# A change to a kernel

A Trainium2 kernel in Tile. Each change is traced through the code before it is run; then its result is given, and at the end why.

## The inputs

From the reference program:

~~~python
D_MODEL = 1024
BATCH = 1
SEQ = 1024
DEPTH = 2
DEC_BATCH = 8
DEC_SEQ = 4
PAST_LEN = 4096
PAGE_SIZE = 128
F32 = jnp.float32
HEAD_DIM = 64
ROT_DIM = HEAD_DIM // 4
ROPE_THETA = 500000.0
BLOCK = 128
A_Q_HEADS = 8
A_KV_HEADS = 2
A_GROUP = A_Q_HEADS // A_KV_HEADS
A_WINDOW = 128
B_DILATIONS = ((128, 1), (512, 4), (2048, 16))
N_B_GROUPS = 3
B_Q_HEADS = 8
B_KV_HEADS = 2
B_GROUP = B_Q_HEADS // B_KV_HEADS
A_QW = A_Q_HEADS * HEAD_DIM
A_KW = A_KV_HEADS * HEAD_DIM
B_QW = N_B_GROUPS * B_Q_HEADS * HEAD_DIM
B_KW = N_B_GROUPS * B_KV_HEADS * HEAD_DIM
MIX0 = A_QW + B_Q_HEADS * HEAD_DIM
IN0 = A_QW + 2 * A_KW + B_QW + 2 * B_KW + MIX0
C_HEADS = 4
C_HEAD_DIM = 256
MIX1 = C_HEADS * C_HEAD_DIM
IN1 = 5 * MIX1 + 2 * C_HEADS
CHUNK = 128
DN_ALPHA = (2 * DEPTH) ** 0.25
DN_BETA = (8 * DEPTH) ** -0.25
LN_EPS = 1e-5
MH_EPS = 1e-6
NEG_INF = -1e30
N_EVEN = (DEPTH + 1) // 2
N_ODD = DEPTH // 2
kernel_name = 'hybrid_swa_dilated_mlstm_deepnorm_step'
~~~

The reference program's inputs, by name, type and shape:

~~~text
x_prompt: float32 [1, 1024, 1024]
x_sample: float32 [8, 4, 1024]
cache_a_kv: float32 [1, 8, 128, 2, 2, 64]
cache_b0_kv: float32 [1, 8, 128, 2, 2, 64]
cache_b1_kv: float32 [1, 8, 512, 2, 2, 64]
cache_b2_kv: float32 [1, 8, 2048, 2, 2, 64]
state_c_mem: float32 [1, 8, 4, 256, 256]
state_c_norm: float32 [1, 8, 4, 256]
state_c_max: float32 [1, 8, 4]
w_in0: float32 [1, 1024, 4096]
sinks0: float32 [1, 8]
w_out0: float32 [1, 1024, 1024]
w_in1: float32 [1, 1024, 5128]
b_gates1: float32 [1, 8]
mh_norm1: float32 [1, 1024]
w_out1: float32 [1, 1024, 1024]
ln_g: float32 [2, 1024]
ln_b: float32 [2, 1024]
~~~

## The kernel

This version passes the check below. Parts that the changes do not touch are left out, as marked.

~~~python
import numpy as np
import concourse.bass as bass
from concourse import mybir
F32 = mybir.dt.float32
F32R = mybir.dt.float32r
AF = mybir.ActivationFunctionType
OP = mybir.AluOpType
AX = mybir.AxisListType
PSUM = bass.MemoryType.PSUM
DRAM = bass.MemoryType.DRAM
TP, TS, T = 1024, 32, 1056
CH = ((0, 384), (384, 384), (768, 288))
DIL = (1, 1, 4, 16)
ROWS = (128, 128, 512, 2048)
CACHES = ('cache_a_kv', 'cache_b0_kv', 'cache_b1_kv', 'cache_b2_kv')
ALPHA = 4 ** 0.25
LN_EPS, MH_EPS = 1e-5, 1e-6
# ... lines 18 to 23 stand in the diff
    def load(self, out, in_):
        return self.nc.sync.dma_start(out, in_)
    def hi(self, out, in_, scale=1.0):
        return self.nc.scalar.activation(out, in_, AF.Copy, scale=scale)
    def lo(self, out, in_, hi, scale=1.0):
        if scale == 1.0:
            return self.nc.vector.tensor_tensor(out, in_, f(hi), OP.subtract)
        return self.nc.vector.scalar_tensor_tensor(out, in_, scale, f(hi), op0=OP.mult, op1=OP.subtract)
    def wtile(self, src):
        raw = self.wraw.tile([128, 1024], F32, tag="wraw", name="wr")
        self.load(raw, src.rearrange("p k c -> p (k c)"))
        wh = self.wsp.tile([128, 8, 128], F32R, tag="wh", name="wh")
        wl = self.wsp.tile([128, 8, 128], F32R, tag="wl", name="wl")
# ... lines 37 to 46 stand in the diff
                nc.tensor.matmul(ps[:, :n], wh[:, k, :], xh[:, k, :n], start=k == 0, stop=False)
# ... lines 48 to 57 stand in the diff
        t2 = self.tmp.tile([128, 384], F32, tag="rt2", name="rt2")
        cs = self.tmp.tile([128, 2, 384], F32, tag="rcs", name="rcs")
        self.load(cs[:, :, :n], self.A['rope'][:, :, t0:t0 + n])
        nc.vector.tensor_tensor(t1[:, :n], ps, cs[:, 0, :n], OP.mult)
        nc.vector.tensor_tensor(t2[0:64, :n], ps[64:128], cs[64:128, 1, :n], OP.mult)
        nc.vector.tensor_tensor(t2[64:128, :n], ps[0:64], cs[0:64, 1, :n], OP.mult)
        nc.vector.tensor_tensor(dst, t1[:, :n], t2[:, :n], OP.add)
    def proj_q(self, g):
        nc = self.nc
        dil = DIL[g]
        QH, QL, QS = self.QH[g], self.QL[g], self.QS[g]
        for j in range(4):
            sh = self.stage.tile([128, T], F32R, tag="sh", name="sh")
            sl = self.stage.tile([128, T], F32R, tag="sl", name="sl")
            qs = self.stage.tile([128, TS], F32, tag="qs", name="qs")
            def evac(c, t0, n, ps):
                src = ps
                if j == 3:
                    rr = self.tmp.tile([128, 384], F32, tag="rr", name="rr")
                    self.rope(rr[:, :n], ps, t0, n)
                    src = rr[:, :n]
                if c == 2:
                    nc.scalar.activation(qs, src[:, 256:288], AF.Copy, scale=0.125)
                    n = 256
                a, b = t0 // dil, (t0 + n) // dil
                def pv(ap):
                    if dil == 1:
                        return ap[:, t0:t0 + n]
                    return ap[:, :TP].rearrange("p (r n) -> p n r", r=dil)[:, a:b, :]
                s = src[:, :n]
                if dil > 1:
# ... lines 89 to 95 stand in the diff
            self.load(QS[r0:r0 + 128, :], qs)
    def proj_kv(self):
        nc, A, O = self.nc, self.A, self.O
# ... lines 99 to 111 stand in the diff
                self.lo(sl[:, :TP], KF[:, j, :TP], sh[:, :TP])
                r0 = 128 * ((j + 1) % 4)
# ... lines 114 to 136 stand in the diff
                for j in range(4):
                    sl_ = 128 * ((j + 1) % 4)
                    nc.tensor.transpose(tk[:m, sl_:sl_ + 128], KF[:, j, 128 * i:128 * i + m], self.ident)
                nc.scalar.activation(KV[:m, 0, :].rearrange("p (h d) -> p d h", h=8),
                                     tk[:m].rearrange("p (d h) -> p d h", h=8), AF.Copy)
                if i < 8:
                    vh = kt.tile([128, 512], F32R, tag="vh", name="vh")
                    vl = kt.tile([128, 512], F32R, tag="vl", name="vl")
# ... lines 145 to 160 left out
        Q1 = self.qp.tile([128, 4, 512], F32R, tag="Q1", name="Q1")
# ... lines 162 to 167 left out
        Q2 = self.qp.tile([65, 4, 512], F32R, tag="Q2", name="Q2")
# ... lines 169 to 176 left out
        src = self.KH.rearrange("(d h) t -> h d t", h=8)[2 * g + kv]
        K1 = self.kp.tile([128, TP], F32R, tag="K1", name="K1")
# ... lines 179 to 190 left out
        src = self.KL.rearrange("(d h) t -> h d t", h=8)[2 * g + kv]
        K2 = self.kp.tile([65, TP], F32R, tag="K2", name="K2")
# ... lines 193 to 221 left out
    def blocks(self, g, qb):
        prev = (g in (0, 1) and qb > 0) or (g == 2 and qb % 2 == 1)
        return ([(qb - 1, 1)] if prev else []) + [(qb, 0)]
    def stats(self, g, kv, hf, Q1, K1, ST):
# ... lines 226 to 235 stand in the diff
                    h = 2 * hp + u
                    q0 = 128 * (qb % 4)
                    nc.tensor.matmul(st[:, u, :], Q1[:, h, q0:q0 + 128], K1[:, w0:w0 + 256], start=True, stop=True)
# ... lines 239 to 246 stand in the diff
        nc.tensor.transpose(tr[:32, :128], ST, self.ident)
        NM = self.sm.tile([32, 128], F32R, tag="NM", name="NM")
        nc.scalar.activation(NM, tr[:32, :128], AF.Copy, scale=-1.0)
        self.load(dst.rearrange("h (b q) -> (h b) q", q=128), f(NM))
    def scores(self, g, kv, hf, Q1, Q2, K1, K2, V, emit):
        nc = self.nc
        for qb in range(4 * hf, 4 * hf + 4):
            q0 = 128 * (qb % 4)
            bl = self.blocks(g, qb)
            av = self.pp.tile([66, 512], F32, tag="av", name="av")
            for bi, (kb, kind) in enumerate(bl):
                sc = self.pp.tile([128, 512], F32, tag="sc", name="sc")
# ... lines 259 to 277 left out
                self.hi(ph, p)
                self.lo(pl, p, ph)
                first, last = bi == 0, bi == len(bl) - 1
                nc.tensor.matmul(av, V[0][:, kb, :], ph, start=first, stop=False)
# ... lines 282 to 287 stand in the diff
        if g == 2:
            r, hf = qb // 2, qb % 2
            return OD.rearrange("p h (n r) -> p h n r", r=4)[:, :, 128 * hf:128 * hf + 128, r]
        return OD.rearrange("p h (n r) -> p h r n", r=16)[:, :, 2 * qb:2 * qb + 2, :]
# ... lines 292 to 295 left out
    def finish(self, OD, ty, kv, sink_nm=None):
# ... lines 297 to 310 left out
    def attn_a(self, kv):
        nc = self.nc
        K1, K2, V = self.k1_load(0, kv), self.k2_load(0, kv), self.v_load(0, kv)
        ST = self.sm.tile([128, 32], F32, tag="ST", name="ST")
# ... lines 315 to 321 stand in the diff
        OD = self.odp.tile([65, 4, TP], F32, tag="OD", name="OD")
        def emit(qb, av):
# ... lines 324 to 337 stand in the diff
        nrt = self.odp.tile([4, 3, TP], F32R, tag="OD", name="nr")
        nr = [nrt[:, i, :] for i in range(3)]
        for i in range(3):
            self.load(f(nr[i]), self.NMB[kv][i])
        c = nr[0]
        for i, dil in ((1, 4), (2, 16)):
            v = nr[i].rearrange("p (r n) -> p n r", r=dil)
            cv = c.rearrange("p (n r) -> p n r", r=dil)
            nc.vector.tensor_tensor(cv, f(cv), f(v), OP.min)
        for i, dil in ((1, 4), (2, 16)):
            v = nr[i].rearrange("p (r n) -> p n r", r=dil)
            cv = c.rearrange("p (n r) -> p n r", r=dil)
            nc.vector.tensor_copy(v, f(cv))
        for i in range(3):
            self.load(self.CM[kv][i], f(nr[i]))
    def attn_b(self, kv):
        nc = self.nc
        OD = self.odp.tile([65, 4, TP], F32, tag="OD", name="OD")
        for gi, g in enumerate((1, 2, 3)):
            K1, K2, V = self.k1_load(g, kv), self.k2_load(g, kv), self.v_load(g, kv)
            def emit(qb, av, g=g):
                o = self.od_view(OD, g, qb)
                a = self.av_view(av[0:65], g)
                if g == 1:
                    nc.vector.tensor_copy(o, a)
                elif g == 2:
                    nc.vector.tensor_tensor(o, a, o, OP.add)
                else:
                    for s in range(2):
                        nc.vector.tensor_tensor(o[:, :, s, :], a[:, :, s, :], o[:, :, s, :], OP.add)
# ... lines 368 to 374 stand in the diff
        sz = self.stage.tile([128, T], F32, tag="sh", name="sz")
        def evac(c, t0, n, ps):
# ... lines 377 to 383 stand in the diff
        QS = sp.tile([128, 8, 32], F32, tag="QS", name="QS")
        nc.gpsimd.memset(QS, 0.0)
        KS = sp.tile([128, 32], F32, tag="KS", name="KS")
        for kv in range(2):
# ... lines 388 to 391 left out
        sT = self.pp.tile([128, 512], F32, tag="sc", name="sT")
        so = sT[:, 0:256].rearrange("p (h t) -> p h t", h=8)
        if g < 2:
            KT = st.tile([128, 8, 128], F32, tag="KT", name="KT")
# ... lines 396 to 400 left out
                KT = st.tile([128, 2, 4, 128], F32, tag="KT", name="KT")
# ... lines 402 to 410 left out
        tr = self.pp.tile([128, 2, 256], F32, tag="tr", name="trs")
# ... lines 412 to 415 left out
        mk = self.masks[:, 0 if g < 2 else 1, :]
# ... lines 417 to 426 left out
        nc, A = self.nc, self.A
        for c in range(2):
            nc.vector.tensor_scalar(sM[:, c, :], sM[:, c, :], rec[:, c:c + 1], None, op0=OP.mult)
        pT = self.pp.tile([128, 512], F32, tag="sc", name="pT")
# ... lines 431 to 441 left out
            VC = st.tile([128, 8, 128], F32, tag="KT", name="VC")
# ... lines 443 to 448 left out
                VC = st.tile([128, 2, 4, 128], F32, tag="KT", name="VC")
# ... lines 450 to 457 left out
        for kv in range(2):
# ... lines 459 to 461 left out
    def sample_attn(self):
        nc = self.nc
        with self.tc.tile_pool(name="smp", bufs=1) as sp, self.tc.tile_pool(name="smt", bufs=4) as st:
# ... lines 465 to 504 left out
        st = self.sm2.tile([128, 2, 6], F32, tag="lst", name="lst")
# ... lines 506 to 528 left out
        kv, h4 = h // 4, h % 4
# ... lines 530 to 540 left out
        for c, (t0, n) in enumerate(CH):
            self.hi(M[c][0][:, j, :n], z[:, t0:t0 + n], 0.5)
            self.lo(M[c][1][:, j, :n], z[:, t0:t0 + n], M[c][0][:, j, :n], 0.5)
    def load_wo(self, src, wp):
        wh, wl = [], []
        for k in range(8):
            raw = self.wraw.tile([128, 1024], F32, tag="wraw", name="wr")
            self.load(raw, src[:, k, :])
            h = wp.tile([128, 1024], F32R, tag=f"oh{k}", name="oh")
            l = wp.tile([128, 1024], F32R, tag=f"ol{k}", name="ol")
            self.hi(h, raw)
            self.lo(l, raw, h)
            wh.append(h)
            wl.append(l)
        return wh, wl
    def out_proj(self, M, W, xres, lnp, consume):
        nc = self.nc
        wh, wl = W
        with self.tc.tile_pool(name="lnp", bufs=2) as lp:
            for i in range(9):
                m = 128 if i < 8 else 32
                c, off = i // 3, 128 * (i % 3)
                mh, ml = M[c]
                xr = lp.tile([128, 1024], F32, tag="xr", name="xr")
                self.load(xr[:m], xres[128 * i:128 * i + m])
                r = lp.tile([128, 1024], F32, tag="r", name="r")
                for n in range(2):
                    ps = self.pp.tile([128, 512], F32, tag="pj", name="py")
                    ns = slice(512 * n, 512 * n + 512)
                    for k in range(8):
                        nc.tensor.matmul(ps[:m], mh[:, k, off:off + m], wh[k][:, ns], start=k == 0, stop=False)
                        nc.tensor.matmul(ps[:m], ml[:, k, off:off + m], wh[k][:, ns], start=False, stop=False)
                        nc.tensor.matmul(ps[:m], mh[:, k, off:off + m], wl[k][:, ns], start=False, stop=k == 7)
                    nc.vector.scalar_tensor_tensor(r[:m, ns], xr[:m, ns], ALPHA, ps[:m], op0=OP.mult, op1=OP.add)
                y = xr
                self.layer_norm(m, i, r, lnp[:, 0, :], lnp[:, 1, :], y, lp)
                consume(i, m, y)
    def layer0(self):
        nc, tc, A, O = self.nc, self.tc, self.A, self.O
# ... lines 580 to 591 left out
        self.FD = [[dt(f"FD{t}{i}", [4, TP]) for i in range(2)] for t in range(2)]
        self.SZ = [dt(f"SZ{j}", [128, T]) for j in range(8)]
        self.X1 = dt("X1", [T, 1024])
        self.VS = self.cst.tile([32, 512], F32, name="VSs")
# ... lines 596 to 631 stand in the diff
        M = [(self.xp.tile([128, 8, n], F32R, tag=f"xh{c}", name=f"mh{c}"),
              self.xp.tile([128, 8, n], F32R, tag=f"xl{c}", name=f"ml{c}")) for c, (t0, n) in enumerate(CH)]
        with tc.tile_pool(name="wo", bufs=1) as wp:
            W = self.load_wo(A['wo0'], wp)
            with tc.tile_pool(name="mp", bufs=1) as self.mp:
                for j in range(8):
                    self.merge0(j, M)
            with tc.tile_pool(name="lnc", bufs=1) as lc:
                lnp = lc.tile([128, 2, 1024], F32, name="lnp")
                self.load(lnp, A['ln'][0].partition_broadcast(128))
                tags = (("x2", self.x2p), ("0", self.xp), ("1", self.xp))
                self.XT1 = []
                def consume(i, m, y):
                    self.load(self.X1[128 * i:128 * i + m], y[:m])
                    c, off = i // 3, 128 * (i % 3)
                    if i % 3 == 0:
                        tg, pool = tags[c]
                        self.XT1.append(tuple(pool.tile([128, 8, CH[c][1]], F32R, tag=f"x{u}{tg}", name=f"x1{u}{c}")
                                              for u in "hl"))
                    xh, xl = self.XT1[c]
                    for hf in range(2):
                        tr = self.pp.tile([128, 4, 128], F32, tag="tr", name="trx")
                        for k in range(4):
                            kk = 4 * hf + k
                            nc.tensor.transpose(tr[:, k, :m], y[:m, 128 * kk:128 * kk + 128], self.ident[:m, :m])
                        ks = slice(4 * hf, 4 * hf + 4)
                        self.hi(xh[:, ks, off:off + m], tr[:, :, :m])
                        self.lo(xl[:, ks, off:off + m], tr[:, :, :m], xh[:, ks, off:off + m])
                self.out_proj(M, W, A['xtok'], lnp, consume)
    def gates(self):
        nc, tc, A, O = self.nc, self.tc, self.A, self.O
        dp = self.dram
        GR = self.GR = dp.tile([2, 4, T], F32, name="GR")
        DCd = dp.tile([4, 16], F32, name="DCd")
        with tc.tile_pool(name="gt", bufs=1) as gp:
# ... lines 667 to 680 left out
                ps = self.pp.tile([128, 512], F32, tag="pj", name="pg")
# ... lines 682 to 729 left out
            tr = self.pp.tile([128, 512], F32, tag="tr", name="trg")
# ... lines 731 to 743 left out
    def token_tail(self, h, i, m, num, so, em, mixf, SZ, t0):
# ... lines 745 to 751 left out
        t = self.ms.tile([128, 256], F32, tag="ht", name="ht")
        nc.vector.scalar_tensor_tensor(t[:m], so[:m], 1.0, num[:m, 0:256], op0=OP.add, op1=OP.mult)
        st = self.ms.tile([128, 6], F32, tag="hst", name="hst")
# ... lines 755 to 758 left out
        nc.vector.tensor_scalar(mv[:m, 1:2], mv[:m, 1:2], c, c, op0=OP.mult, op1=OP.mult)
        rs, nb = self.rstd(m, mv, MH_EPS, "h")
        nc.vector.tensor_scalar(w[:m, 2:3], rs[:m], c, None, op0=OP.mult)
        nc.scalar.activation(t[:m], t[:m], AF.Identity, scale=w[:m, 2:3], bias=nb[:m])
# ... lines 763 to 803 stand in the diff
            self.load(raw, A['w1vo'][h][:, k:k + 2, :].rearrange("p k c -> p (k c)"))
            vh = self.vo.tile([128, 2, 512], F32R, tag="voh", name="voh")
            vl = self.vo.tile([128, 2, 512], F32R, tag="vol", name="vol")
# ... lines 807 to 815 stand in the diff
            xh, xl = self.XT1[c]
            ps = self.pp.tile([128, 512], F32, tag="pj", name="pvo")
            for k in range(8):
                vh, vl = wv[k // 2][0][:, k % 2, :], wv[k // 2][1][:, k % 2, :]
                nc.tensor.matmul(ps[:m], xh[:, k, off:off + m], vh, start=k == 0, stop=False)
                nc.tensor.matmul(ps[:m], xl[:, k, off:off + m], vh, start=False, stop=False)
                nc.tensor.matmul(ps[:m], xh[:, k, off:off + m], vl, start=False, stop=k == 7)
            V = self.ms.tile([128, 258], F32, tag="V", name="V")
            nc.gpsimd.memset(V[:, 256:258], 1.0)
# ... lines 825 to 835 stand in the diff
            kw = self.ms.tile([128, 256], F32, tag="kw", name="kw")
            nc.scalar.activation(kw[:m], tk[:m, 0:256], AF.Copy, scale=self.TM[:m, i, 4 + h:5 + h])
            num = self.pp.tile([128, 512], F32, tag="av", name="num")
            nc.tensor.matmul(num[:m, 0:257], SP[:m, :m], V[:m, 0:257], start=True, stop=i == 0)
# ... lines 840 to 846 stand in the diff
                    if i == 0:
                        nc.vector.tensor_copy(C[:, k, 0:257], U[:, 0:257])
                    else:
                        nc.vector.scalar_tensor_tensor(C[:, k, 0:257], C[:, k, 0:257], self.DC[:, h, i:i + 1],
                                                       U[:, 0:257], op0=OP.mult, op1=OP.add)
                if i == 7:
                    self.load(O['cmemp'][h].rearrange("(k p) v -> p k v", p=128), C[:, :, 0:256])
                    nc.vector.tensor_copy(self.NC[:, 64 + 2 * h:66 + 2 * h], C[:, :, 256])
            else:
                QP = self.ms.tile([128, 2, 9, 32], F32, tag="QP", name="QP", bufs=1)
# ... lines 857 to 885 stand in the diff
        with tc.tile_pool(name="l1c", bufs=1) as lc:
            self.TM = lc.tile([128, 9, 12], F32, name="TM")
            self.DC = lc.tile([128, 4, 16], F32, name="DC")
            self.NC = lc.tile([128, 72], F32, name="NC")
            self.mhg = lc.tile([128, 8], F32, name="mhg")
            self.load(self.mhg, A['mhg'])
            self.caus = lc.tile([128, 160], F32, name="caus")
            self.load(self.caus, A['caus'])
            self.seqm = lc.tile([32, 8], F32, name="seqm")
            self.load(self.seqm, A['seqm'])
            self.nT = lc.tile([128, 8, 4, 2], F32, name="nT")
# ... lines 897 to 906 stand in the diff
            nc.vector.tensor_copy(NR, tr[:72, 0:128])
            self.load(O['cnorms'].rearrange("s h (k p) -> (s h k) p", p=128), NR[0:64])
            self.load(O['cnormp'].rearrange("h (k p) -> (h k) p", p=128), NR[64:72])
    def out1(self):
        nc, tc, A, O = self.nc, self.tc, self.A, self.O
# ... lines 912 to 914 left out
        with tc.tile_pool(name="wo1", bufs=1) as wp:
# ... lines 916 to 925 left out
            with tc.tile_pool(name="lnc1", bufs=1) as lc:
# ... lines 927 to 931 left out
    def shift_caches(self):
        for g in range(4):
            R = ROWS[g]
            for s in range(8):
                n = (R - 4) * 256 // 16
                src = self.A[CACHES[g]][s, 4:R].rearrange("r c -> (r c)").rearrange("(a n) -> a n", n=n)
                dst = self.O['kvs'][g][s, 0:R - 4].rearrange("r k c -> (r k c)").rearrange("(a n) -> a n", n=n)
                self.load(dst, src)
    def body(self):
        nc, tc = self.nc, self.tc
        with tc.tile_pool(name="dram", bufs=1, space=DRAM) as self.dram, \
                tc.tile_pool(name="cst", bufs=1) as self.cst, \
                tc.tile_pool(name="sm2", bufs=2) as self.sm2, \
                tc.tile_pool(name="wraw", bufs=2) as self.wraw, \
                tc.tile_pool(name="xp", bufs=1) as self.xp, \
                tc.tile_pool(name="psum", bufs=2, space=PSUM) as pp:
            class PP:
                nb = {"pj": 2, "sc": 2, "av": 1, "st": 2, "tr": 1}
                def tile(s, shape, dt, tag, name):
                    return pp.tile(shape, dt, tag=tag, name=name, bufs=s.nb[tag])
            self.pp = PP()
            self.ident = self.cst.tile([128, 128], F32, name="ident")
            self.load(self.ident, self.A['ident'])
            self.mhalf = self.cst.tile([128, 1], F32, name="mhalf")
            nc.vector.memset(self.mhalf, -0.5)
            with tc.tile_pool(name="wsp", bufs=2) as self.wsp:
                self.layer0()
            with tc.tile_pool(name="x2p", bufs=1) as self.x2p:
                self.out0()
                self.layer1()
                self.shift_caches()
                self.out1()
def arrays(inp):
    c = np.ascontiguousarray
    a = {k: np.asarray(v) for k, v in inp.items()}
    d = {}
    x = np.concatenate([a['x_prompt'][0], a['x_sample'].reshape(TS, 1024)], 0)
    d['xtok'] = c(x)
# ... lines 970 to 973 left out
    def heads(first):
# ... lines 975 to 994 left out
    for g, name in enumerate(CACHES):
        ca = a[name][0]
        R = ROWS[g]
# ... lines 998 to 1010 left out
    d['w1f'] = c(np.stack([tiles(o + 128 * j + np.arange(128)) for o in (0, 1024, 4096) for j in range(8)]))
# ... lines 1012 to 1035 left out
    rope = np.zeros((128, 2, T), np.float32)
    rope[:, 0] = np.repeat(np.concatenate([co, co]), 8, axis=0)
    rope[:, 1] = np.repeat(np.concatenate([si, -si]), 8, axis=0)
    d['rope'] = rope
# ... lines 1040 to 1048 stand in the diff
    nn = np.arange(32)[None]
    tt, ss = (tok % 4)[:, None], (tok // 4)[:, None]
    ma = np.concatenate([np.where(kk >= tt, 0, NEG), np.where((nn // 4 == ss) & (nn % 4 <= tt), 0, NEG)], 1)
    mb = np.concatenate([np.zeros((128, 128)), np.where(nn == tok[:, None], 0, NEG)], 1)
# ... lines 1053 to 1058 left out
def build(tc, a, o):
    A = dict(a)
    A['kt'] = [a[f'kt{g}'] for g in range(4)]
    A['vc'] = [a[f'vc{g}'] for g in range(4)]
    O = dict(o)
# ... lines 1064 to 1086 left out
~~~

## The check

Each version is built for the chip and then run in the instruction-level simulator with its race detector on. The run must end, and the outputs must be finite and agree with the reference within bounds. A version can fail by a data race, a semaphore race, a deadlock, NaN or inf, wrong values, a read of memory that it has not written, or a refusal by the build. The simulator fills memory that was never written with NaN and refuses most reads of bytes that still belong to an earlier tile. Tile gives a tile its slot at its first write; tiles of one tag take their slots in the order in which the code first writes them, while other ready work may be reordered; a deadlock over slots is found when the kernel is built.

## Change 1, to the kernel above

~~~diff
--- before.py
+++ after.py
@@ -18,6 +18,21 @@
 NEG = -1e30
 def f(ap):
     return ap.bitcast(F32)
+def weave(*streams):
+    live = [[g, 0.0, tot] for g, tot in streams]
+    while live:
+        for x in sorted(live, key=lambda x: x[1] / x[2]):
+            try:
+                w = next(x[0])
+            except StopIteration:
+                live.remove(x)
+                break
+            if w is not None:
+                x[1] += w
+                break
+def run(g):
+    for _ in g:
+        pass
 class Builder:
     def __init__(self, tc, A, O):
         self.tc, self.nc, self.A, self.O = tc, tc.nc, A, O
@@ -37,10 +52,11 @@
         self.hi(wh.rearrange("p k c -> p (k c)"), raw)
         self.lo(wl.rearrange("p k c -> p (k c)"), raw, wh.rearrange("p k c -> p (k c)"))
         return wh, wl
-    def proj_feat(self, src, X, evac):
-        nc = self.nc
-        wh, wl = self.wtile(src)
-        for c, (t0, n) in enumerate(CH):
+    def proj_feat(self, src, X, evac, W=None, chunks=(0, 1, 2)):
+        nc = self.nc
+        wh, wl = W or self.wtile(src)
+        for c in chunks:
+            t0, n = CH[c]
             ps = self.pp.tile([128, 512], F32, tag="pj", name="pj")
             xh, xl = X[c]
             for k in range(8):
@@ -48,10 +64,7 @@
                 nc.tensor.matmul(ps[:, :n], wh[:, k, :], xl[:, k, :n], start=False, stop=False)
                 nc.tensor.matmul(ps[:, :n], wl[:, k, :], xh[:, k, :n], start=False, stop=k == 7)
             evac(c, t0, n, ps[:, :n])
-    def split_x(self, c, k, raw, X):
-        n = CH[c][1]
-        self.hi(X[c][0][:, k, :n], raw)
-        self.lo(X[c][1][:, k, :n], raw, X[c][0][:, k, :n])
+            yield n * 0.0102
     def rope(self, dst, ps, t0, n):
         nc = self.nc
         t1 = self.tmp.tile([128, 384], F32, tag="rt1", name="rt1")
@@ -89,7 +102,7 @@
                     s = s.rearrange("p (n r) -> p n r", r=dil)
                 self.hi(pv(sh), s, 0.125)
                 self.lo(pv(sl), s, pv(sh), 0.125)
-            self.proj_feat(self.A['w0f'][4 + 4 * g + j], self.X0, evac)
+            yield from self.proj_feat(self.A['w0f'][4 + 4 * g + j], self.X0, evac)
             r0 = 128 * ((j + 1) % 4)
             self.load(QH[r0:r0 + 128, :], f(sh[:, :TP]))
             self.load(QL[r0:r0 + 128, :], f(sl[:, :TP]))
@@ -99,13 +112,34 @@
         tc = self.tc
         with tc.tile_pool(name="kvp", bufs=1) as kp, tc.tile_pool(name="kvt", bufs=2) as kt:
             KF = kp.tile([128, 4, T], F32, name="KF")
+            xraw = lambda: kp.tile([128, 2, 384], F32, tag="xraw", name="xraw", bufs=4)
+            W = []
+            def load_w(j):
+                raw = kp.tile([128, 1024], F32, tag="kwr", name="kwr", bufs=2)
+                self.load(raw, A['w0f'][j].rearrange("p k c -> p (k c)"))
+                wh = kp.tile([128, 8, 128], F32R, tag="kwh", name="kwh", bufs=4)
+                wl = kp.tile([128, 8, 128], F32R, tag="kwl", name="kwl", bufs=4)
+                self.hi(wh.rearrange("p k c -> p (k c)"), raw)
+                self.lo(wl.rearrange("p k c -> p (k c)"), raw, wh.rearrange("p k c -> p (k c)"))
+                W.append((wh, wl))
+            for c, (t0, n) in enumerate(CH):
+                for k in range(0, 8, 2):
+                    if c == 0 and k == 2:
+                        load_w(0)
+                    raw = xraw()
+                    self.load(raw[:, :, :n], A['xT'][:, k:k + 2, t0:t0 + n])
+                    self.hi(self.X0[c][0][:, k:k + 2, :], raw[:, :, :n])
+                    self.lo(self.X0[c][1][:, k:k + 2, :], raw[:, :, :n], self.X0[c][0][:, k:k + 2, :])
+                for j in range(4):
+                    if c == 0 and j:
+                        load_w(j)
+                    def evac(c, t0, n, ps):
+                        if j == 3:
+                            self.rope(KF[:, 3, t0:t0 + n], ps, t0, n)
+                        else:
+                            nc.scalar.activation(KF[:, j, t0:t0 + n], ps, AF.Copy)
+                    run(self.proj_feat(None, self.X0, evac, W[j], (c,)))
             for j in range(4):
-                def evac(c, t0, n, ps):
-                    if j == 3:
-                        self.rope(KF[:, 3, t0:t0 + n], ps, t0, n)
-                    else:
-                        nc.scalar.activation(KF[:, j, t0:t0 + n], ps, AF.Copy)
-                self.proj_feat(A['w0f'][j], self.X0, evac)
                 sh = self.stage.tile([128, T], F32R, tag="sh", name="sh")
                 sl = self.stage.tile([128, T], F32R, tag="sl", name="sl")
                 self.hi(sh[:, :TP], KF[:, j, :TP])
@@ -114,23 +148,25 @@
                 self.load(self.KH[r0:r0 + 128, :], f(sh[:, :TP]))
                 self.load(self.KL[r0:r0 + 128, :], f(sl[:, :TP]))
                 self.load(self.KS[r0:r0 + 128, :], KF[:, j, TP:T])
-            wvh = kp.tile([128, 8, 512], F32R, name="wvh")
-            wvl = kp.tile([128, 8, 512], F32R, name="wvl")
+            wv = []
             for k in range(0, 8, 2):
-                raw = self.wraw.tile([128, 1024], F32, tag="wraw", name="wr")
+                raw = kp.tile([128, 1024], F32, tag="kwr", name="kwr", bufs=2)
                 self.load(raw, A['w0v'][:, k:k + 2, :].rearrange("p k c -> p (k c)"))
-                h = wvh[:, k:k + 2, :].rearrange("p k c -> p (k c)")
-                self.hi(h, raw)
-                self.lo(wvl[:, k:k + 2, :].rearrange("p k c -> p (k c)"), raw, h)
+                vh = kp.tile([128, 2, 512], F32R, tag="kwh", name="wvh", bufs=4)
+                vl = kp.tile([128, 2, 512], F32R, tag="kwl", name="wvl", bufs=4)
+                self.hi(vh.rearrange("p k c -> p (k c)"), raw)
+                self.lo(vl.rearrange("p k c -> p (k c)"), raw, vh.rearrange("p k c -> p (k c)"))
+                wv.append((vh, vl))
             for i in range(9):
                 m = 128 if i < 8 else 32
                 c, off = i // 3, 128 * (i % 3)
                 xh, xl = self.X0[c]
                 ps = self.pp.tile([128, 512], F32, tag="pj", name="pj")
                 for k in range(8):
-                    nc.tensor.matmul(ps[:m], xh[:, k, off:off + m], wvh[:, k, :], start=k == 0, stop=False)
-                    nc.tensor.matmul(ps[:m], xl[:, k, off:off + m], wvh[:, k, :], start=False, stop=False)
-                    nc.tensor.matmul(ps[:m], xh[:, k, off:off + m], wvl[:, k, :], start=False, stop=k == 7)
+                    vh, vl = wv[k // 2][0][:, k % 2, :], wv[k // 2][1][:, k % 2, :]
+                    nc.tensor.matmul(ps[:m], xh[:, k, off:off + m], vh, start=k == 0, stop=False)
+                    nc.tensor.matmul(ps[:m], xl[:, k, off:off + m], vh, start=False, stop=False)
+                    nc.tensor.matmul(ps[:m], xh[:, k, off:off + m], vl, start=False, stop=k == 7)
                 KV = kt.tile([128, 2, 512], F32, tag="KV", name="KV")
                 nc.scalar.activation(KV[:m, 1, :], ps[:m], AF.Copy)
                 tk = self.pp.tile([128, 512], F32, tag="tr", name="tk")
@@ -226,10 +262,10 @@
         nc = self.nc
         for qb in range(4 * hf, 4 * hf + 4):
             prev = len(self.blocks(g, qb)) > 1
-            if g == 3:
-                w0, mk = (128 * qb, 2) if qb % 2 == 0 else (128 * qb - 128, 3)
-            else:
-                w0, mk = (128 * qb - 128, 0) if prev else (128 * qb, 1)
+            own = 128 if prev or (g == 3 and qb % 2) else 0
+            w0 = 128 * qb - own
+            c0, n = (0, 256) if prev else (own, 128)
+            mk = self.maskq[:, 256:384] if g == 3 else self.maskq[:, 256 - n:256]
             for hp in range(2):
                 st = self.pp.tile([128, 2, 256], F32, tag="st", name="st")
                 for u in range(2):
@@ -239,8 +275,9 @@
                 for u in range(2):
                     h = 2 * hp + u
                     junk = self.sm.tile([128, 256], F32, tag="junk", name="junk")
-                    nc.vector.tensor_tensor_reduce(junk, st[:, u, :], self.maskq[:, mk, :], 1.0, -3e38,
+                    nc.vector.tensor_tensor_reduce(junk[:, :n], st[:, u, c0:c0 + n], mk, 1.0, -3e38,
                                                    OP.add, OP.max, ST[:, 8 * h + qb:8 * h + qb + 1])
+            yield 0.45
     def neg_rows(self, ST, dst):
         nc = self.nc
         tr = self.pp.tile([128, 512], F32, tag="tr", name="trm")
@@ -282,6 +319,7 @@
                 nc.tensor.matmul(av, V[1][:, kb, :], ph, start=False, stop=False)
                 nc.tensor.matmul(av, V[0][:, kb, :], pl, start=False, stop=last)
             emit(qb, av)
+            yield 1.1 * len(bl)
     def od_view(self, OD, g, qb):
         if g in (0, 1):
             return OD[:, :, 128 * qb:128 * qb + 128]
@@ -315,7 +353,7 @@
         Q1s = []
         for hf in range(2):
             Q1 = self.q1_load(0, kv, hf)
-            self.stats(0, kv, hf, Q1, K1, ST)
+            yield from self.stats(0, kv, hf, Q1, K1, ST)
             Q1s.append(Q1)
         nc.vector.tensor_tensor(ST, ST, self.sinkb[:, 32 * kv:32 * kv + 32], OP.max)
         self.neg_rows(ST, self.NMA[kv])
@@ -324,14 +362,14 @@
             nc.vector.tensor_copy(self.od_view(OD, 0, qb), self.av_view(av[0:65], 0))
         for hf in range(2):
             Q2 = self.q2_load(0, kv, hf, self.NMA[kv])
-            self.scores(0, kv, hf, Q1s[hf], Q2, K1, K2, V, emit)
+            yield from self.scores(0, kv, hf, Q1s[hf], Q2, K1, K2, V, emit)
         self.finish(OD, 0, kv, self.NMA[kv])
     def attn_b_stats(self, g, kv):
         K1 = self.k1_load(g, kv)
         ST = self.sm.tile([128, 32], F32, tag="ST", name="ST")
         for hf in range(2):
             Q1 = self.q1_load(g, kv, hf)
-            self.stats(g, kv, hf, Q1, K1, ST)
+            yield from self.stats(g, kv, hf, Q1, K1, ST)
         self.neg_rows(ST, self.NMB[kv][g - 1])
     def attn_b_max(self, kv):
         nc = self.nc
@@ -368,7 +406,7 @@
             for hf in range(2):
                 Q1 = self.q1_load(g, kv, hf)
                 Q2 = self.q2_load(g, kv, hf, self.CM[kv][g - 1])
-                self.scores(g, kv, hf, Q1, Q2, K1, K2, V, emit)
+                yield from self.scores(g, kv, hf, Q1, Q2, K1, K2, V, emit)
         self.finish(OD, 1, kv)
     def proj_z0(self, j):
         nc = self.nc
@@ -377,7 +415,7 @@
             th = self.tmp.tile([128, 384], F32, tag="rt1", name="th")
             nc.scalar.activation(th[:, :n], ps, AF.Tanh, scale=0.5)
             nc.vector.scalar_tensor_tensor(sz[:, t0:t0 + n], th[:, :n], 1.0, ps, op0=OP.add, op1=OP.mult)
-        self.proj_feat(self.A['w0f'][20 + j], self.X0, evac)
+        yield from self.proj_feat(self.A['w0f'][20 + j], self.X0, evac)
         self.load(self.SZ[j], sz)
     def sample_group(self, g, sp, st):
         nc, A = self.nc, self.A
@@ -596,36 +634,43 @@
         self.OS = self.cst.tile([128, 8, 32], F32, name="OSs")
         self.X0 = [(self.xp.tile([128, 8, n], F32R, tag=f"xh{c}", name=f"xh{c}"),
                     self.xp.tile([128, 8, n], F32R, tag=f"xl{c}", name=f"xl{c}")) for c, (t0, n) in enumerate(CH)]
-        for c, (t0, n) in enumerate(CH):
-            for k in range(0, 8, 2):
-                raw = self.wraw.tile([128, 2, 384], F32, tag="wraw", name="xr")
-                self.load(raw[:, :, :n], A['xT'][:, k:k + 2, t0:t0 + n])
-                self.hi(self.X0[c][0][:, k:k + 2, :], raw[:, :, :n])
-                self.lo(self.X0[c][1][:, k:k + 2, :], raw[:, :, :n], self.X0[c][0][:, k:k + 2, :])
-        with tc.tile_pool(name="stage", bufs=1) as self.stage, tc.tile_pool(name="tmp", bufs=1) as self.tmp:
+        with tc.tile_pool(name="stage", bufs=1, side="right") as self.stage, \
+                tc.tile_pool(name="tmp", bufs=1, side="right") as self.tmp:
             self.proj_kv()
             with tc.tile_pool(name="qp", bufs=2) as self.qp, tc.tile_pool(name="kp", bufs=2) as self.kp, \
                     tc.tile_pool(name="vp", bufs=2) as self.vp, tc.tile_pool(name="ppool", bufs=2) as self.ppool, \
                     tc.tile_pool(name="odp", bufs=1) as self.odp, tc.tile_pool(name="sm", bufs=1) as self.sm:
-                self.maskq = self.sm.tile([128, 4, 256], F32, name="maskq")
+                self.maskq = self.sm.tile([128, 384], F32, name="maskq")
                 self.load(self.maskq, A['maskq'])
                 self.sinkb = self.sm.tile([128, 64], F32, name="sinkb")
                 self.load(self.sinkb, A['sinkb'])
                 self.sinkc = self.sm.tile([32, 2], F32, name="sinkc")
                 self.load(self.sinkc, A['sinkc'])
-                self.proj_q(0)
-                self.attn_a(0)
-                self.attn_a(1)
-                for g in (1, 2, 3):
-                    self.proj_q(g)
-                for kv in range(2):
+                run(self.proj_q(0))
+                self.done = 0
+                def projections():
                     for g in (1, 2, 3):
-                        self.attn_b_stats(g, kv)
-                    self.attn_b_max(kv)
-                for kv in range(2):
-                    self.attn_b(kv)
-                for j in (0, 1, 2, 3, 4, 5, 6, 7):
-                    self.proj_z0(j)
+                        yield from self.proj_q(g)
+                        self.done = g
+                def attention():
+                    for kv in range(2):
+                        yield from self.attn_a(kv)
+                    for g in (1, 2):
+                        while self.done < g:
+                            yield None
+                        for kv in range(2):
+                            yield from self.attn_b_stats(g, kv)
+                weave((projections(), 129), (attention(), 62))
+                def gate_path():
+                    for j in range(8):
+                        yield from self.proj_z0(j)
+                def attention_b():
+                    for kv in range(2):
+                        yield from self.attn_b_stats(3, kv)
+                        self.attn_b_max(kv)
+                    for kv in range(2):
+                        yield from self.attn_b(kv)
+                weave((gate_path(), 86), (attention_b(), 85))
         self.sample_attn()
     def out0(self):
         nc, tc, A = self.nc, self.tc, self.A
@@ -763,41 +808,33 @@
         tr = self.pp.tile([128, 4, 128], F32, tag="tr", name="trh")
         for k in range(2):
             nc.tensor.transpose(tr[:, k, :m], t[:m, 128 * k:128 * k + 128], self.ident[:m, :m])
-            nc.vector.scalar_tensor_tensor(mixf[:, k, t0:t0 + m], tr[:, k, :m], self.mhg[:, 2 * h + k:2 * h + k + 1],
+            nc.vector.scalar_tensor_tensor(mixf[:, k, :m], tr[:, k, :m], self.mhg[:, 2 * h + k:2 * h + k + 1],
                                            SZ[:, k, t0:t0 + m], op0=OP.mult, op1=OP.mult)
-    def mlstm_head(self, h):
-        nc, A, O = self.nc, self.A, self.O
-        QT = self.xp.tile([128, 2, T], F32, tag="xh2", name="QT")
-        QW = self.hp.tile([128, 2, T], F32, tag="QW", name="QW")
-        KT = self.xp.tile([128, 2, T], F32, tag="xl2", name="KTh")
-        SZ = self.hp.tile([128, 2, T], F32, tag="SZ", name="SZ")
-        NC2 = self.hp.tile([128, 2, T], F32, tag="mixf", name="ngcw")
-        NG, CW = NC2[:, 0, :], NC2[:, 1, :]
-        self.load(NG, self.GR[0, h].partition_broadcast(128))
-        self.load(CW, self.GR[1, h].partition_broadcast(128))
-        PW = self.hp.tile([128, 8, 128], F32, tag="PW", name="PW")
-        for i in range(8):
-            nc.vector.scalar_tensor_tensor(PW[:, i, :], NG[:, 128 * i:128 * i + 128], self.TM[:, i, h:h + 1],
-                                           self.caus[:, 0:128], op0=OP.add, op1=OP.min)
-        nc.scalar.activation(PW, PW, AF.Exp)
-        PS = self.ms.tile([32, 32], F32, tag="PS", name="PS")
-        nc.vector.scalar_tensor_tensor(PS, NG[:32, TP:T], self.TM[:32, 8, h:h + 1], self.caus[:32, 128:160],
-                                       op0=OP.add, op1=OP.min)
-        nc.scalar.activation(PS, PS, AF.Exp)
+    def proj_head(self, h):
+        nc, A = self.nc, self.A
+        if h % 2:
+            QT = self.xp.tile([128, 2, T], F32, tag="xl2", name="QT")
+        else:
+            QT = self.hp.tile([128, 2, T], F32, tag="QT", name="QT", bufs=1)
+        KT = self.hp.tile([128, 2, T], F32, tag="KTh", name="KTh")
+        SZ = self.xp.tile([128, 2, T], F32, tag="xh2", name="SZ")
+        self.heads[h] = QT, KT, SZ
         for k in range(2):
             def evq(c, t0, n, ps):
                 nc.scalar.activation(QT[:, k, t0:t0 + n], ps, AF.Copy)
-                nc.vector.tensor_tensor(QW[:, k, t0:t0 + n], ps, CW[:, t0:t0 + n], OP.mult)
             def evk(c, t0, n, ps):
                 nc.scalar.activation(KT[:, k, t0:t0 + n], ps, AF.Copy, scale=1 / 16)
-            self.proj_feat(A['w1f'][2 * h + k], self.XT1, evq)
-            self.proj_feat(A['w1f'][8 + 2 * h + k], self.XT1, evk)
+            yield from self.proj_feat(A['w1f'][2 * h + k], self.XT1, evq)
+            yield from self.proj_feat(A['w1f'][8 + 2 * h + k], self.XT1, evk)
         for k in range(2):
             def evz(c, t0, n, ps):
                 th = self.ms.tile([128, 384], F32, tag="ht", name="zth")
                 nc.scalar.activation(th[:, :n], ps, AF.Tanh, scale=0.5)
                 nc.vector.scalar_tensor_tensor(SZ[:, k, t0:t0 + n], th[:, :n], 1.0, ps, op0=OP.add, op1=OP.mult)
-            self.proj_feat(A['w1f'][16 + 2 * h + k], self.XT1, evz)
+            yield from self.proj_feat(A['w1f'][16 + 2 * h + k], self.XT1, evz)
+    def chunks_head(self, h):
+        nc, A, O = self.nc, self.A, self.O
+        QT, KT, SZ = self.heads[h]
         wv = []
         for k in range(0, 8, 2):
             raw = self.wraw.tile([128, 1024], F32, tag="wraw", name="wr")
@@ -807,9 +844,8 @@
             self.hi(vh.rearrange("p k c -> p (k c)"), raw)
             self.lo(vl.rearrange("p k c -> p (k c)"), raw, vh.rearrange("p k c -> p (k c)"))
             wv.append((vh, vl))
-        mixf = self.hp.tile([128, 2, T], F32, tag="mixf", name="mixf")
-        C = self.hp.tile([128, 2, 258], F32, tag="C", name="C")
-        for i in range(9):
+        C = self.hp.tile([128, 2, 258], F32, tag="C", name="C", bufs=1)
+        for i in (8, 0, 1, 2, 3, 4, 5, 6, 7):
             m = 128 if i < 8 else 32
             t0 = 128 * i
             c, off = i // 3, 128 * (i % 3)
@@ -825,11 +861,23 @@
             nc.scalar.activation(V[:m, 0:256], ps[:m, 0:256], AF.Copy)
             so = self.ms.tile([128, 256], F32, tag="so", name="so")
             nc.scalar.activation(so[:m], ps[:m, 256:512], AF.Tanh, scale=0.5)
+            yield 5.2
+            G = self.ms.tile([128, 2, 128], F32, tag="G", name="G")
+            for u in range(2):
+                self.load(G[:, u, :m], self.GR[u, h, t0:t0 + m].partition_broadcast(128))
+            PW = self.ms.tile([128, 128], F32, tag="PW", name="PW")
+            nc.vector.scalar_tensor_tensor(PW[:m, :m], G[:m, 0, :m], self.TM[:m, i, h:h + 1],
+                                           self.caus[:m, 0:128] if i < 8 else self.caus[:m, 128:160],
+                                           op0=OP.add, op1=OP.min)
+            nc.scalar.activation(PW[:m, :m], PW[:m, :m], AF.Exp)
+            QW = self.ms.tile([128, 2, 128], F32, tag="QW", name="QW")
+            nc.vector.tensor_tensor(QW[:, :, :m], QT[:, :, t0:t0 + m],
+                                    G[:, 1, :m].unsqueeze(1).to_broadcast([128, 2, m]), OP.mult)
             S = self.pp.tile([128, 512], F32, tag="sc", name="S")
             for k in range(2):
                 nc.tensor.matmul(S[:m, :m], KT[:, k, t0:t0 + m], QT[:, k, t0:t0 + m], start=k == 0, stop=k == 1)
             SP = self.ms.tile([128, 128], F32, tag="SP", name="SP")
-            nc.vector.tensor_tensor(SP[:m, :m], S[:m, :m], PW[:, i, :] if i < 8 else PS, OP.mult)
+            nc.vector.tensor_tensor(SP[:m, :m], S[:m, :m], PW[:m, :m], OP.mult)
             tk = self.pp.tile([128, 512], F32, tag="tr", name="tkk")
             for k in range(2):
                 nc.tensor.transpose(tk[:m, 128 * k:128 * k + 128], KT[:, k, t0:t0 + m], self.ident)
@@ -840,7 +888,7 @@
             if i < 8:
                 if i:
                     for k in range(2):
-                        nc.tensor.matmul(num[:, 0:257], QW[:, k, t0:t0 + 128], C[:, k, 0:257], start=False, stop=k == 1)
+                        nc.tensor.matmul(num[:, 0:257], QW[:, k, :], C[:, k, 0:257], start=False, stop=k == 1)
                 for k in range(2):
                     U = self.pp.tile([128, 512], F32, tag="st", name="U")
                     nc.tensor.matmul(U[:, 0:257], kw[:, 128 * k:128 * k + 128], V[:, 0:257], start=True, stop=True)
@@ -857,29 +905,31 @@
                 nc.gpsimd.memset(QP, 0.0)
                 for k in range(2):
                     d = QP[:, k].rearrange("p s t -> p (s t)")[:, 0:288].rearrange("p (s u) -> p s u", u=36)[:, :, 0:4]
-                    nc.vector.tensor_copy(d, QW[:, k, TP:T].rearrange("p (s t) -> p s t", t=4))
-                kwm = self.ms.tile([32, 4, 256], F32, tag="kwm", name="kwm", bufs=1)
+                    nc.vector.tensor_copy(d, QW[:, k, :m].rearrange("p (s t) -> p s t", t=4))
+                kwm = self.ms.tile([32, 2, 256], F32, tag="kwm", name="kwm", bufs=1)
                 for s in range(8):
-                    if s % 4 == 0:
-                        nc.vector.tensor_tensor(kwm, kw[:32].unsqueeze(1).to_broadcast([32, 4, 256]),
-                                                self.seqm[:, s:s + 4].unsqueeze(2).to_broadcast([32, 4, 256]), OP.mult)
+                    if s % 2 == 0:
+                        nc.vector.tensor_tensor(kwm, kw[:32].unsqueeze(1).to_broadcast([32, 2, 256]),
+                                                self.seqm[:, s:s + 2].unsqueeze(2).to_broadcast([32, 2, 256]), OP.mult)
                     Cs = self.cp.tile([128, 2, 257], F32, tag="Cs", name="Cs")
                     self.load(Cs[:, :, 0:256], A['cmem'][s, h].rearrange("(k p) v -> p k v", p=128))
                     nc.vector.tensor_copy(Cs[:, :, 256], self.nT[:, s, h, :])
                     for k in range(2):
                         nc.tensor.matmul(num[:32, 0:257], QP[:, k, s, :], Cs[:, k, 0:257], start=False,
                                          stop=s == 7 and k == 1)
-                    Cn = Cs
                     for k in range(2):
                         U = self.pp.tile([128, 512], F32, tag="st", name="Us")
-                        nc.tensor.matmul(U[:, 0:257], kwm[:, s % 4, 128 * k:128 * k + 128], V[:32, 0:257],
+                        nc.tensor.matmul(U[:, 0:257], kwm[:, s % 2, 128 * k:128 * k + 128], V[:32, 0:257],
                                          start=True, stop=True)
-                        nc.vector.scalar_tensor_tensor(Cn[:, k, 0:257], Cs[:, k, 0:257], self.DC[:, h, 8 + s:9 + s],
+                        nc.vector.scalar_tensor_tensor(Cs[:, k, 0:257], Cs[:, k, 0:257], self.DC[:, h, 8 + s:9 + s],
                                                        U[:, 0:257], op0=OP.mult, op1=OP.add)
-                    self.load(O['cmems'][s, h].rearrange("(k p) v -> p k v", p=128), Cn[:, :, 0:256])
-                    nc.vector.tensor_copy(self.NC[:, 8 * s + 2 * h:8 * s + 2 * h + 2], Cn[:, :, 256])
+                    self.load(O['cmems'][s, h].rearrange("(k p) v -> p k v", p=128), Cs[:, :, 0:256])
+                    nc.vector.tensor_copy(self.NC[:, 8 * s + 2 * h:8 * s + 2 * h + 2], Cs[:, :, 256])
+                    yield 1.7
+            mixf = self.ms.tile([128, 2, 128], F32, tag="mixf", name="mixf")
             self.token_tail(h, i, m, num, so, self.TM[:m, i, 8 + h:9 + h], mixf, SZ, t0)
-        self.load(self.MX[h].rearrange("k p t -> p k t"), mixf)
+            self.load(self.MX[h][:, :, t0:t0 + m].rearrange("k p t -> p k t"), mixf[:, :, :m])
+            yield 3.2
     def layer1(self):
         nc, tc, A, O = self.nc, self.tc, self.A, self.O
         self.MX = self.dram.tile([4, 2, 128, T], F32, name="MX")
@@ -897,10 +947,13 @@
             self.load(self.nT, A['nT'])
             with tc.tile_pool(name="wsp1", bufs=2) as self.wsp:
                 self.gates()
-                with tc.tile_pool(name="hp", bufs=1) as self.hp, tc.tile_pool(name="vo", bufs=4) as self.vo, \
+                with tc.tile_pool(name="hp", bufs=2) as self.hp, tc.tile_pool(name="vo", bufs=4) as self.vo, \
                         tc.tile_pool(name="ms", bufs=2) as self.ms, tc.tile_pool(name="cp", bufs=3) as self.cp:
-                    for h in range(4):
-                        self.mlstm_head(h)
+                    self.heads = {}
+                    run(self.proj_head(0))
+                    for h in range(3):
+                        weave((self.proj_head(h + 1), 65), (self.chunks_head(h), 90))
+                    run(self.chunks_head(3))
             tr = self.pp.tile([128, 512], F32, tag="tr", name="trn")
             nc.tensor.transpose(tr[:72, 0:128], self.NC, self.ident)
             NR = lc.tile([72, 128], F32, name="NR")
@@ -1040,9 +1093,8 @@
     q, k = np.arange(128)[:, None], np.arange(128)[None, :]
     own = np.where(k <= q, 0, NEG)
     prev = np.where(k >= q, 0, NEG)
-    no = np.full((128, 128), NEG)
     own2 = np.where((k <= q) & (k // 64 == q // 64), 0, NEG)
-    mq = np.stack([np.concatenate(z, 1) for z in ((prev, own), (own, no), (own2, no), (no, own2))], 1)
+    mq = np.concatenate([prev, own, own2], 1)
     d['maskq'] = mq.astype(np.float32)
     tok = np.arange(128) % 32
     kk = np.arange(128)[None]
~~~

### Trace

1. Hunks in order.
- `weave` and `run` are new, and `proj_feat` becomes a generator with `W` and `chunks`.
- `proj_kv`: X0 is now split per chunk; tags `xraw` (4), `kwr` (2), `kwh`/`kwl` (4), the last three also used for the V weights.
- `stats`: `maskq` becomes [128, 384], with `own`, `c0`, `n`, `mk`; yields are added there and in `scores`, `attn_*` and `proj_z0`.
- `layer0`: `stage` and `tmp` go to the right side; two weaves of projections with attention.
- `token_tail` and `mlstm_head`: split into `proj_head` and `chunks_head`; QT alternates `xl2`/`QT`, KT in `KTh` (2), SZ in xp tag `xh2`; G, PW, QW and mixf become per chunk; token block 8 goes first; `kwm` is halved.
- `layer1`: hp gets bufs=2; `weave((self.proj_head(h + 1), 65), (self.chunks_head(h), 90))`.
- `arrays`: `maskq` is three 128-column blocks.

2. `weave` itself. Can it spin for ever? Only `attention` yields None, in `while self.done < g: yield None`. The for loop then goes on to the projections stream, whose yields are positive and which sets `self.done = g`. On StopIteration the stream is removed and the scan restarts. It ends.

3. `proj_kv`. At c=0, k=2, `load_w(0)` runs, then `load_w(j)` for j=1..3, so `W[j]` exists before each `run(self.proj_feat(None, self.X0, evac, W[j], (c,)))`. The four W pairs fill the four `kwh`/`kwl` slots until c=2. The first `wvh` write, [128,2,512] = 4096 bytes like [128,8,128], comes after all those matmuls in code, and none of them depends on it. V index k=7 reads `wv[3]`, row 1. No fault there.

4. `stats` masks. Is the right window reduced?
- g=0, qb=0: own=0, w0=0, n=128, mk = 128:256 (own).
- g=1, qb=5: prev, own=128, w0=512, n=256, mk = 0:256 (prev, own).
- g=3, qb=7: own=128, w0=768, c0=128, n=128, mk = own2.
- g=3, qb=6: w0=768, c0=0.

All columns lie within 1024, and the operands are [128,n] on both sides. The dropped columns only carried -1e30. This agrees with the host's `[prev, own, own2]`. Lines 259 to 277 of `scores` are left out; nothing is concluded from them.

5. First two weaves: do the streams block each other over slots? The projections hold `sh`, `sl`, `qs` across yields; `pj` is evacuated before `yield n * 0.0102`. Attention holds K, Q, ST and OD across yields; `st`, `sc` and `av` are consumed before them. In the printed lines no tag held by one stream is needed by the other. `attn_b_max(kv)` follows the three stats of that kv, so NMB is written. `finish` is left out.

6. `chunks_head`, its data. G's two rows come from `self.GR[u, h, t0:t0 + m]`, written in `gates` as before. PW uses G[:,0] and TM, with caus 128:160 for m=32. QW = QT × G[:,1] broadcast over k. For i=8 (m=32) QP reads `QW[:, k, :m]`, its 32 columns. mixf is stored per chunk into MX over all nine blocks. Running block 8 first does not touch C; i=0 still initialises it by `tensor_copy`. `kwm` at s=2 is rewritten with `seqm[:, 2:4]`, and the matmul reads `s % 2`. Values agree.

7. Slots in the third weave, QT and KT. QT of head 0 is tag `QT`, head 1 is `xl2`, so neighbours differ. `KTh` has two slots from hp. Head 2's tiles come up only after `chunks_head(0)` has been traced completely. These two close.

8. SZ: `SZ = self.xp.tile([128, 2, T], F32, tag="xh2", name="SZ")` for every head, and xp has bufs=1. In the weave with h=0, does `proj_head(1)` write its SZ while SZ(0) is still wanted? SZ(0) is read by `token_tail` as `SZ[:, k, t0:t0 + m]` for each block until i=7.

Run by hand: q and k projections are 4 × 1056 × 0.0102 = 43.1 of 65, or 0.663. The chunk stream after block 8 stands at 5.2 + 13.6 + 3.2 = 22.0, then 30.4, 38.8, 47.2, 55.6 after blocks 0 to 3, and 60.8 (0.676) at block 4's first yield. So evz c=0 is traced there. The order goes on:
- projection 47.0/65 = 0.723;
- block 4's tail, to 64.0/90 = 0.711;
- block 5's V projection, 69.2 (0.769);
- evz c=1, 0.783;
- block 5's tail, 72.4 (0.804);
- evz c=2, 0.829;
- block 6's V projection.

Thus SZ(1)'s first write is traced before the tails of blocks 4 to 7, which read SZ(0) in the only slot.

9. Can the scheduler simply let SZ(1) wait and run the rest? The release of SZ(0) depends on all its accessors, including block 7's. Meanwhile evz c=0 has filled a `pj` bank and a `zth` tile, tag `ht`, in ms with 2 slots. Both are read by the `scalar_tensor_tensor` into SZ(1), which has no slot, so both stay held.

Tag `ht` in code order: zth c0, t of block 4, zth c1, t of block 5. After block 4's t is released, zth c1 takes that slot and is held for the same reason. The t of block 5 finds both slots held.

Tag `pj`: evz c0, block 5's `pvo`, evz c1, evz c2, block 6's `pvo`. evz c0 and c1 hold both banks, so evz c2 and then block 6's `pvo` cannot start.

Block 5's tail needs `ht` before it reads SZ(0), and blocks 6 and 7 also need `pj`. SZ(0) therefore is never released, SZ(1) never gets its slot, and `pj` and `ht` are never freed. Tiles of one tag are first written in code order, so reordering cannot put block 5's t or block 6's `pvo` ahead. The cycle closes on every schedule.

10. Other places. `vo` with four slots is held by one head only, and the next head's load is traced after it. `C` with bufs=1 likewise. Space in layer 1: hp goes from 31504 to 27408 bytes, and ms gains 7168 less 256 and 2048, a net growth of about 768 bytes. The total rests partly on left-out lines, so the sum cannot be formed. The `kvp` growth likewise leaves room on the printed lines.

11. Weighing. The masks, loads and order of values trace correctly. The single `xh2` slot for SZ, woven with `pj` and `ht`, makes a certain cycle already at h=0, found at the build. A refusal for space is only possible, since it hangs on unseen lines. The forecast is a deadlock over slots.

Verdict before the run: it deadlocks (chance of passing: 6 in 100).

### Result

The version deadlocked.

~~~text
DeadlockException: Deadlock detected!
Tile QP_11232 (needed by I-11233, InstMemset from kernel.py::905) is waiting for a slot of tag 'QP' (without tag= or offset=, a tile's tag is its name) of pool 'ms' (bufs=1); all of that tag's slots are held by QP_9791.
Tile Cs_9863 (needed by I-9865, InstTensorCopy from kernel.py::916) is waiting for a slot of tag 'Cs' (without tag= or offset=, a tile's tag is its name) of pool 'cp' (bufs=3); all of that tag's slots are held by Cs_9797, Cs_9836, Cs_9850.
Tile wh_9686 (needed by I-9688, InstActivation from kernel.py::42) is waiting for a slot of tag 'wh' (without tag= or offset=, a tile's tag is its name) of pool 'wsp1' (bufs=2); all of that tag's slots are held by wh_9179, wh_9445.
Tile wr_9722 (needed by I-9723, InstDMACopy from kernel.py::40) is waiting for a slot of tag 'wraw' of pool 'wraw' (bufs=2); all of that tag's slots are held by wr_9684, wr_9716.
Tile voh_9718 (needed by I-9720, InstActivation from kernel.py::42) is waiting for a slot of tag 'voh' (without tag= or offset=, a tile's tag is its name) of pool 'vo' (bufs=4); all of that tag's slots are held by voh_8277, voh_8283, voh_8289, voh_8295.
Tile SZ_8242 (needed by I-9210, InstTensorScalarPtr from kernel.py::833) is waiting for a slot of tag 'xh2' of pool 'xp' (bufs=1); all of that tag's slots are held by SZ_7723.
Tile pj_9385 (needed by I-9386, InstMatmult from kernel.py::63) is waiting for a slot of tag 'pj' (without tag= or offset=, a tile's tag is its name) of pool 'psum' (bufs=2); all of that tag's slots are held by pj_9183, pj_9299.
Tile V_9766 (needed by I-9767, InstMemset from kernel.py::860) is waiting for a slot of tag 'V' (without tag= or offset=, a tile's tag is its name) of pool 'ms' (bufs=2); all of that tag's slots are held by V_9438, V_9588.
[cut]
~~~

## Trying a fix

Steps 8 and 9 found this: SZ_8242 waits for tag `xh2` (bufs=1) held by SZ_7723, while pj_9183 and pj_9299 hold both `pj` slots against pj_9385. The message is cut. Writing SZ inside its own chunk stream keeps one slot enough.

~~~diff
--- before.py
+++ after.py
@@ -818,6 +818,5 @@
             QT = self.hp.tile([128, 2, T], F32, tag="QT", name="QT", bufs=1)
         KT = self.hp.tile([128, 2, T], F32, tag="KTh", name="KTh")
-        SZ = self.xp.tile([128, 2, T], F32, tag="xh2", name="SZ")
-        self.heads[h] = QT, KT, SZ
+        self.heads[h] = QT, KT
         for k in range(2):
             def evq(c, t0, n, ps):
@@ -827,4 +826,8 @@
             yield from self.proj_feat(A['w1f'][2 * h + k], self.XT1, evq)
             yield from self.proj_feat(A['w1f'][8 + 2 * h + k], self.XT1, evk)
+    def chunks_head(self, h):
+        nc, A, O = self.nc, self.A, self.O
+        QT, KT = self.heads[h]
+        SZ = self.xp.tile([128, 2, T], F32, tag="xh2", name="SZ")
         for k in range(2):
             def evz(c, t0, n, ps):
@@ -833,7 +836,4 @@
                 nc.vector.scalar_tensor_tensor(SZ[:, k, t0:t0 + n], th[:, :n], 1.0, ps, op0=OP.add, op1=OP.mult)
             yield from self.proj_feat(A['w1f'][16 + 2 * h + k], self.XT1, evz)
-    def chunks_head(self, h):
-        nc, A, O = self.nc, self.A, self.O
-        QT, KT, SZ = self.heads[h]
         wv = []
         for k in range(0, 8, 2):
@@ -953,5 +953,5 @@
                     run(self.proj_head(0))
                     for h in range(3):
-                        weave((self.proj_head(h + 1), 65), (self.chunks_head(h), 90))
+                        weave((self.proj_head(h + 1), 43), (self.chunks_head(h), 111))
                     run(self.chunks_head(3))
             tr = self.pp.tile([128, 512], F32, tag="tr", name="trn")
~~~

Every read of SZ(h) is now traced before SZ(h+1) is written, so one `xh2` slot suffices, and the `ht` tiles belong to one stream. No space is added. The new risk is `wh` and `wl`: both streams hold one pair across yields, which exactly fills two slots, and each pair is released by matmuls already traced. A space or value fault hidden so far remains possible, but seems less likely than a pass. Chance of passing: 84 in 100.

The patched version passed the check.

The run confirms that tracing `evz` at the head of `chunks_head` removes the deadlock, with no space or value fault behind it; the patched version was not run on a chip. It cures the fault for the check and keeps the change. Given up is the weave of a head's gate projection with the previous head's blocks. It is woven with the next head's q and k projections instead, and head 3's runs alone. The new weights 43 and 111 were not tested apart.

## Why change 1 failed

The rule comes from the settled facts on Tile: a slot is given at first write, tiles of one tag are first written in code order, and a release waits for all accessors. A tile in a single slot may therefore be written only where the last reader of its predecessor is already traced, if the write holds tiles that this reader needs.

Before the change `mlstm_head` ran heads one after another, with SZ from `hp`, so each head's `token_tail` calls came before the next head's `evz`.

On a chip. The build stops while the instructions are being ordered, so no program exists and nothing reaches a chip.

The trace in hindsight. Steps 8 and 9 decided it: one `xh2` slot, early `evz`, held `pj`. The message confirms the SZ and `pj` waits; the `ht` part follows from the code order, but the printed lines of the message do not show it.

Step 7 holds: head 2's tiles come up only after `chunks_head(0)` has been traced completely. QT(2) takes tag `QT` and KT(2) the slot of head 0, and the last reads of both are traced by then. The patched version leaves both as they were and passed.

Recounted: 4 × 1056 × 0.0102 = 43.1; 22.0/90 after block 8; 60.8/90 = 0.676 against 0.663: all hold. Step 5 left `finish` and step 10 the space sum on left-out lines; the pass of the patched version, which adds no tile, shows no fault in either.

To carry over. When two streams are interleaved, check each tag whose single slot passes from one stream's tile to the other's: if the new tile's first write is traced before the old tile's last read, see which shared tiles that write holds and whether the old readers need them.
